# Two-branch attention layer with product-key routed experts and final normalization

A Trainium2 kernel in Tile, and a series of changes to it. Each change is traced through the code, then its result is given.

The kernel projects the input with three-term matmuls over high and low parts, runs two attention branches, gates and merges them, and routes every token to 16 product keys per head. The first `ND` tokens are computed densely: `u_products` runs over 128 blocks of experts, the Gelu results go to `h_d`, and a gate matrix built from one-hot products goes to `g_d`. The remaining tokens are served by `send`, which gathers one expert row per partition by indirect DMA, and `row_step`, which multiplies or accumulates that row on the Vector engine. The last phase multiplies the gated blocks into `acc`, adds the gathered sums and the residual, and normalizes the output. Ordering comes from tracked tile accesses and the slots of each tag, with manual NOSYNC edges that only steer the order of the schedule.

## The inputs

The reference program's inputs, by name, type and shape:

~~~text
x: float32 [1, 512, 2048]
positions: int32 [1, 512]
meta_tokens: float32 [16, 2048]
norm_mix_g: float32 [1, 2048]
w_in: float32 [1, 2048, 8256]
mla_q_norm_g: float32 [1, 512]
mla_w_uq: float32 [1, 512, 1536]
mla_kv_norm_g: float32 [1, 512]
mla_w_uk: float32 [1, 512, 1024]
mla_w_uv: float32 [1, 512, 1024]
w_branch_a: float32 [1, 1024, 2048]
w_branch_b: float32 [1, 1024, 2048]
w_out: float32 [1, 2048, 2048]
norm_ffn_g: float32 [1, 2048]
peer_w_q: float32 [1, 2048, 2048]
peer_sub_keys: float32 [1, 8, 2, 128, 128]
peer_u: float32 [1, 16384, 2048]
peer_v: float32 [1, 16384, 2048]
final_norm_g: float32 [2048]
~~~

## The kernel

This version passes the check below. Parts that the changes do not touch are left out, as marked.

~~~python
import math
from contextlib import ExitStack
import numpy as np
import concourse.bass as bass
import concourse.tile as tile
from concourse import mybir
F32 = mybir.dt.float32
F32R = mybir.dt.float32r
BF16 = mybir.dt.bfloat16
F16 = mybir.dt.float16
I32 = mybir.dt.int32
U32 = mybir.dt.uint32
AF = mybir.ActivationFunctionType
ALU = mybir.AluOpType
AX = mybir.AxisListType
PSUM = bass.MemoryType.PSUM
DRAM = bass.MemoryType.DRAM
NOSYNC = mybir.DependencyInfo(mybir.DependencyClass.NoSync, mybir.DependencyReason.DATA)
SYNC = mybir.DependencyInfo(mybir.DependencyClass.Sync, mybir.DependencyReason.DATA)
P = 128
D = 2048
KC = D // P
SEQ = 512
META = 16
LEN = SEQ + META
XW = 576
EPS = 1e-6
NEG = -1e30
H = 8
QL = 512
ROPE = 64
NK = 128
NE = NK * NK
TOPK = 16
TA = SEQ - P
NS = 128, 64
NB = sum(NS[1:])
ND = TA - NB
BO = [sum(NS[i + 1:]) for i in range(len(NS))]
BC = [slice(ND + BO[i], ND + BO[i] + n) for i, n in enumerate(NS)]
NT = 3
GRP = 4
TB, TH = 32, 16
NBT = -(-ND // TH)
GW = 32768.0
QM, QS = 3, 5
NG = NK // GRP
STAY = (6, 7)
STEPS = [[(g, q) for q in ((0, 1, 2) if i % 2 == 0 else (3, 4, 5)) for g in (i - 1, i) if 0 <= g < NG] +
         [(i, q) for q in STAY if i < NG] for i in range(NG + 1)]
BLOCKS = [b for step in STEPS for b in step]
assert len(set(BLOCKS)) == len(BLOCKS) == 8 * NG
IN_SPLITS = (512, 512, 64, 1024, 1024, 1024, D, D)
OFFS = np.cumsum((0,) + IN_SPLITS)
CONST = {}
MIXER_CONST = ("perm", "freq", "sign", "halfpi")
EARLY_CONST = ("tri", "neg")
# ... lines 58 to 84 left out
CONST_ARR = _constants()
MLA_MASK = np.zeros((4, LEN + SEQ), np.float32)
# ... lines 87 to 89 left out
SELECT = np.concatenate([np.arange(P)[:, None] * n // P == np.arange(n)[None, :] for n in NS[1:]], axis=1).astype(np.float32)
GAINS = {"mix": (0, 16), "q": (16, 20), "kv": (20, 24), "ffn": (24, 40), "fin": (40, 56)}
FRONT = []
# ... lines 93 to 113 left out
FIDX = {n: i for i, n in enumerate(FRONT)}
def _layout(x, positions, meta_tokens, norm_mix_g, w_in, mla_q_norm_g, mla_w_uq, mla_kv_norm_g,
# ... lines 116 to 121 left out
    def blk(w):
        n = w.shape[0] // P
        return np.ascontiguousarray(w.reshape(n, P, P).transpose(1, 0, 2)).reshape(P, n * P)
    def half(w, hf):
        return blk(w[hf * 1024:(hf + 1) * 1024])
    def tile_of(name, m, hf):
# ... lines 128 to 171 left out
    return {"front": front, "ut": c(ut), "vb": c(vb), "u": c(u), "v": c(v), "xt": c(xt),
            "pos": c(pos[None]), "gains": c(gains), "mla_mask": MLA_MASK, "select": SELECT, "const": CONST_ARR[0], "const_m": CONST_ARR[1], "const_e": CONST_ARR[2],
            "iota": c(np.broadcast_to(np.arange(P, dtype=np.float32), (P, P)))}
def _two_pi_pieces(scale):
    out, rest = [], 2.0 * math.pi * scale
    for _ in range(4):
        e = math.frexp(rest)[1]
        q = math.ldexp(math.floor(math.ldexp(rest, 11 - e)), e - 11)
        out.append(q)
        rest -= q
    return out
class Tail:
    def __init__(self, t, first):
        self.t, self.first = t, first
    def __getitem__(self, key):
        k, n = self.first + key[1].start // P, (key[1].stop - key[1].start) // P
        return self.t[:, k, SEQ - P:] if n == 1 else self.t[:, k:k + n, SEQ - P:]
def body(tc, nc, a, dbg=None):
    V, S, T, G, SP = nc.vector, nc.scalar, nc.tensor, nc.gpsimd, nc.sync
    top = ExitStack()
    cp = top.enter_context(tc.tile_pool(name="const", bufs=1, side="left"))
    wp = top.enter_context(tc.tile_pool(name="weights", bufs=3, side="left"))
    pp = top.enter_context(tc.tile_pool(name="psum", bufs=8, space=PSUM))
    dp = top.enter_context(tc.tile_pool(name="dram", bufs=1, space=DRAM))
    def ps_tile(name="ps"):
        return pp.tile([P, 512], F32, name=name, tag="ps")
    more = {"n": 0, "pool": None, "tails": None}
    def raw_half():
        return wp.tile([P, 1024], F32, name="wr", tag="wr", bufs=4)
    def wtile(src, eng=None, parts=False):
# ... lines 202 to 205 left out
        else:
            w_ = more["pool"] if more["pool"] is not None and more["n"] % 4 == 0 else wp
            hi = w_.tile([P, 1024], F32R, name="wh", tag="wh")
            lo = w_.tile([P, 1024], F32R, name="wl", tag="wl")
        def load(s):
            SP.dma_start(raw[:, s], src[:, s])
            r = raw[:, s].rearrange("p (k c) -> p k c", c=P) if isinstance(hi, Tail) else raw[:, s]
            more["last"] = S.activation(hi[:, s], r, AF.Copy)
            sub = (eng or V).tensor_sub(lo[:, s], r, hi[:, s].bitcast(F32))
            if eng is not G:
                more["lo"] = sub
# ... lines 217 to 219 left out
        return hi, lo
    def front(name, m=0, hf=0, eng=None, parts=False):
        return wtile(a["front"][FIDX[(name, m, hf)]], eng, parts)
    def mm3(ps, wh, wl, xh, xl, start, stop):
        T.matmul(ps, wl, xh, start=start, stop=False)
        T.matmul(ps, wh, xl, start=False, stop=False)
        T.matmul(ps, wh, xh, start=False, stop=stop)
    def split(hi, lo, src, eng=None):
        S.activation(hi, src, AF.Copy)
        (eng or V).tensor_sub(lo, src, hi.bitcast(F32))
    def dump(name, ap):
        if dbg is not None and name in dbg:
            SP.dma_start(dbg[name], ap)
    def ln_exp(after=None):
        ins = S.preload_act_table_set("natural_log_exp_and_others")
        if after is not None:
            tc.add_manual_dep(ins.ins, after.ins.name, NOSYNC, reason="after the last function of another set")
    ln_exp()
    gn = cp.tile([P, 56], F32, name="gn")
    SP.dma_start(gn, a["gains"])
    csts = [cp.tile([P, CONST_ARR[0].shape[1]], F32, name="cst")]
    def C(k):
        return csts[CONST[k][0]][:, CONST[k][1]:CONST[k][2]]
    def gain(k):
        return gn[:, GAINS[k][0]:GAINS[k][1]]
    ident, ones = C("ident"), C("ones")
    gates = dp.tile([2, KC, P, SEQ], F32, name="gates")
    ht_d = dp.tile([KC, P, SEQ], F32, name="ht_d")
    gwb_d = dp.tile([NB, P], F32, name="gwb_d")
    eob_d = dp.tile([NB, P], I32, name="eob_d")
    xn_d = dp.tile([NB, D], F32, name="xn_d")
    h_d = dp.tile([NG, P, GRP, ND], F32, name="h_d")
    g_d = dp.tile([NG, P, NBT, GRP, TH], F32, name="g_d")
    def rstd(out, ssq, n, dim, pool, tags=("rs_v", "rs_r", "rs_t"), bufs=None):
        w = n // (2 if n > 512 else 1)
        for c0 in range(0, n, w):
            ps = ps_tile()
            T.matmul(ps[:, :w], ones, ssq[:, c0:c0 + w], start=True, stop=True)
            if tags is None:
                v, r0, t = (x[:, :w] for x in pool)
            else:
                v = pool.tile([P, 512], F32, name="rs_v", tag=tags[0], bufs=bufs)
                r0 = pool.tile([P, 512], F32, name="rs_r", tag=tags[1], bufs=bufs)
                t = pool.tile([P, 512], F32, name="rs_t", tag=tags[2], bufs=bufs)
                v, r0, t = v[:, :w], r0[:, :w], t[:, :w]
            S.activation(t, ps[:, :w], AF.Ln, scale=1.0 / dim, bias=C("eps"))
            V.tensor_scalar(v, ps[:, :w], 1.0 / dim, EPS, ALU.mult, ALU.add)
            S.activation(r0, t, AF.Exp, scale=-0.5)
            V.tensor_mul(t, r0, r0)
            V.tensor_mul(t, t, v)
            V.tensor_scalar(t, t, -0.5, 1.5, ALU.mult, ALU.add)
            V.tensor_mul(out[:, c0:c0 + w], r0, t)
    mixer = ExitStack()
    mp = mixer.enter_context(tc.tile_pool(name="mixer", bufs=1, side="left"))
    csts.append(mp.tile([P, CONST_ARR[1].shape[1]], F32, name="cst_m"))
    tri_r = mp.tile([P, P], F32R, name="tri_r")
    ones_r = mp.tile([P, P], F32R, name="ones_r")
    bf = mp.tile([P, 2 * P], BF16, name="bf")
    ident_b, neg_b = bf[:, :P], bf[:, P:2 * P]
    cos_t = mp.tile([P, LEN], F32, name="cos_t")
    sin_t = mp.tile([P, LEN], F32, name="sin_t")
    yb = mp.tile([P, H, SEQ], F32, name="yb")
    low = ExitStack()
    lw = low.enter_context(tc.tile_pool(name="low", bufs=1, side="left", reuse_waits="tile"))
    cqs = lw.tile([P, 4, SEQ], F32, name="cqs")
    ckvs = lw.tile([P, 4, LEN], F32, name="ckvs")
    krs = lw.tile([P, LEN], F32, name="krs")
    stage = ExitStack()
    xp = stage.enter_context(tc.tile_pool(name="x", bufs=1, side="right"))
    xh = xp.tile([P, KC, XW], F32R, name="xh")[:, :, :LEN]
    xl = xp.tile([P, KC, XW], F32R, name="xl")[:, :, :LEN]
    rx = xp.tile([P, LEN], F32, name="rx")
    xp.tile([P, META], F32, name="pad_x")
    ssx = krs
    QC = [(META, SEQ)]
    KCOLS = [(0, 264), (264, 264)]
    def proj(name, m, cols):
        pss = [ps_tile() for _ in cols]
        for hf in range(2):
            wh, wl = front(name, m, hf)
            for k in range(8):
                kk = hf * 8 + k
                s = slice(k * P, (k + 1) * P)
                for ps, (c0, n) in zip(pss, cols):
                    mm3(ps[:, :n], wh[:, s], wl[:, s], xh[:, kk, c0:c0 + n], xl[:, kk, c0:c0 + n],
                        kk == 0, kk == KC - 1)
        return pss
    first = [ps_tile(), ps_tile()]
    with tc.tile_pool(name="load", bufs=3, side="right") as lp:
        nil = lp.tile([P, SEQ], BF16, name="nil", bufs=1)
# ... lines 310 to 313 left out
        def load_x(c):
            raw = lp.tile([P, LEN], F32, name="raw", bufs=KC)
            SP.dma_start(raw, a["xt"][c])
            more["xh"] = S.activation(xh[:, c], raw, AF.Copy, scale=gain("mix")[:, c:c + 1])
            more["xl"] = V.scalar_tensor_tensor(xl[:, c], raw, gain("mix")[:, c:c + 1], xh[:, c].bitcast(F32),
                                   ALU.mult, ALU.subtract)
            raws.append(raw)
# ... lines 321 to 336 left out
        for c, raw in enumerate(raws):
            sq = S.activation(ssx if c == 0 else raw, raw, AF.Square)
            tc.add_manual_dep(sq.ins, more["xh"].ins.name, NOSYNC, reason="after the parts")
            if c:
                add = V.tensor_add(ssx, ssx, raw)
                tc.add_manual_dep(add.ins, more["xl"].ins.name, NOSYNC, reason="after the parts")
# ... lines 343 to 346 left out
    ap_ = stage.enter_context(tc.tile_pool(name="sba", bufs=1, side="right"))
    csts.append(ap_.tile([P, 1344], F32, name="cst_e", tag="ex"))
# ... lines 349 to 352 left out
    def evac(dst, pss, cols):
        for ps, (c0, n) in zip(pss, cols):
            o = c0 - cols[0][0]
            ins = V.tensor_mul(dst[:, o:o + n], ps[:, :n], rx[:, c0:c0 + n])
        return ins
    def lora_sum(raw, n, tag):
        ssq = ap_.tile([P, LEN], F32, name="lssq", tag=tag, bufs=1)[:, :n]
        for m in range(4):
            if m == 0:
                G.tensor_mul(ssq, raw[:, m], raw[:, m])
            else:
                sq = ap_.tile([P, LEN], F32, name="lsq", tag="ex", bufs=1)[:, :n]
                G.tensor_mul(sq, raw[:, m], raw[:, m])
                G.tensor_add(ssq, ssq, sq)
        return ssq
    def lora_norm(raw, ssq, n, gk):
        r = ap_.tile([P, LEN], F32, name="lr", tag="ex", bufs=1)[:, :n]
        rstd(r, ssq, n, QL, ap_, ("spl", "vh", "vl"))
        for m in range(4):
            V.scalar_tensor_tensor(raw[:, m], raw[:, m], gain(gk)[:, m:m + 1], r, ALU.mult, ALU.mult)
# ... lines 373 to 381 left out
    SO = (0, 512, 912, 1184, 1328, 1344)
    SN = (512, 400, 272, 144, 16)
    SJ = (0, 112, 240, 368, 496)
    SG = ((0, (0,)), (512, (1,)), (912, (2, 3, 4)))
    kh = ap_.tile([P, 640], F32R, name="kh")
    kl = ap_.tile([P, 640], F32R, name="kl")
    vr = ap_.tile([P, 640], F32, name="vr")
# ... lines 389 to 393 left out
    def sb_q(h):
        qh = ap_.tile([P, SEQ], F32R, name="qh", bufs=2)
        ql = ap_.tile([P, SEQ], F32R, name="ql", bufs=2)
        qraw = vr[:, :SEQ]
        evac(qraw, proj("sq", h, QC), QC)
        split(qh, ql, qraw)
        qhl[h] = (qh, ql)
    def sb_k(h):
        kraw = ap_.tile([P, 1344], F32, name="kraw", tag="ex")[:, :LEN]
        evac(kraw, proj("sk", h, KCOLS), KCOLS)
        split(kh[:, :LEN], kl[:, :LEN], kraw)
    def sb_v(h):
        evac(vr, proj("sv", h, KCOLS), KCOLS)
    def sb_vt(h):
        vh = ap_.tile([P, 5, P], F32R, name="vh")
        vl = ap_.tile([P, 5, P], F32R, name="vl")
        for t0, n in ((0, 4), (4, 1)):
            ps = ps_tile()
            for j in range(n):
                T.transpose(ps[:, j * P:(j + 1) * P], vr[:, (t0 + j) * P:(t0 + j + 1) * P], ident)
            o = ps[:, :n * P].rearrange("p (j d) -> p j d", d=P)
            split(vh[:, t0:t0 + n], vl[:, t0:t0 + n], o)
        vhl[h] = (vh, vl)
    def sb_z(h):
        qh, ql = qhl.pop(h)
        zs = ap_.tile([P, 1344], F32, name="zs")
        ex = ap_.tile([P, 1344], F32, name="ex")
        sph = ap_.tile([P, 1344], F32R, name="sph")
        spl = ap_.tile([P, 1344], F32R, name="spl")
# ... lines 423 to 442 left out
        rsh = ap_.tile([P, 832], F32R, name="rsh")
        rsl = ap_.tile([P, 832], F32R, name="rsl")
# ... lines 445 to 447 left out
    def sb_c(h):
# ... lines 449 to 465 left out
        ah = ap_.tile([P, 1344], F32R, name="ah", tag="sph")
        al = ap_.tile([P, 1344], F32R, name="al", tag="spl")
# ... lines 468 to 482 left out
    def gate(n):
        for _ in range(n):
            m, gi = gate_todo.pop(0)
            gt = ap_.tile([P, SEQ], F32, name="gt")
            ev = evac(gt, proj(("ga", "gb")[gi], m, QC), QC)
            S.dma_start(gates[gi, m], gt)
    def rotary():
        pi_ = ap_.tile([P, LEN], I32, name="pi_", tag="zs", bufs=1)
        ang = ap_.tile([P, LEN], F32, name="ang", tag="ex", bufs=1)
        k1 = ap_.tile([P, LEN], F32, name="k1", tag="sph", bufs=1)
        k0 = ap_.tile([P, LEN], F32, name="k0", tag="spl", bufs=1)
# ... lines 494 to 544 left out
    yp = yap.enter_context(tc.tile_pool(name="ya", bufs=1, side="right", reuse_waits="tile"))
    yah = yp.tile([P, H, SEQ], F32R, name="yah")
    yal = yp.tile([P, H, SEQ], F32R, name="yal")
    yp.tile([P, 16], F32, name="pad_ya")
    stage = ExitStack()
    lp = stage.enter_context(tc.tile_pool(name="mla", bufs=1, side="right", reuse_waits="tile"))
    cqh = lp.tile([P, 4, SEQ], F32R, name="cqh")
    cql = lp.tile([P, 4, SEQ], F32R, name="cql")
    ckh = lp.tile([P, 4, LEN], F32R, name="ckh")
    ckl = lp.tile([P, 4, LEN], F32R, name="ckl")
    kx = lp.tile([P, LEN], F32R, name="kx")
    kt = lp.tile([P, LEN], F32R, name="kt")
# ... lines 557 to 559 left out
    def rope(raw, cols):
        for c0, n in cols:
            r = raw[:, c0 - cols[0][0]:c0 - cols[0][0] + n]
            ps = ps_tile()
            T.matmul(ps[:, :n], C("perm"), r, start=True, stop=True)
            V.tensor_mul(ps[:, :n], ps[:, :n], sin_t[:, c0:c0 + n])
            G.tensor_mul(r, r, cos_t[:, c0:c0 + n])
            V.tensor_add(r, r, ps[:, :n])
    A, B, M = slice(0, ROPE), slice(ROPE, P), slice(ROPE, ROPE + 4)
# ... lines 569 to 572 left out
    masks = lp.tile([P, 1344], F32, name="masks", tag="pt", bufs=2)
    G.dma_start(masks[M, :LEN + SEQ], a["mla_mask"])
    low.close()
    lq = stage.enter_context(tc.tile_pool(name="rotary", bufs=1, side="left", reuse_waits="tile"))
    qt = [lq.tile([P, SEQ], F32R, name=n) for n in ("qt0", "qt1")]
# ... lines 578 to 580 left out
    def values(hf):
        vnh = lp.tile([P, 5, 512], F32R, name="vnh")
        vnl = lp.tile([P, 5, 512], F32R, name="vnl")
# ... lines 584 to 596 left out
    def lora(w, j, xh_, xl_, cols):
        wh, wl = w
        pss = [ps_tile() for _ in cols]
        for k in range(4):
            s = slice(j * 512 + k * P, j * 512 + (k + 1) * P)
            for ps, (c0, n) in zip(pss, cols):
                mm3(ps[:, :n], wh[:, s], wl[:, s], xh_[:, k, c0:c0 + n], xl_[:, k, c0:c0 + n], k == 0, k == 3)
        return pss
    vn, qk, pts = {}, {}, {}
    PO = (0, 144, 416, 816, 1344)
    def mla_r(hf):
        w = front("uqr", hf)
        for j in range(2):
            (ps,) = lora(w, j, cqh, cql, [(0, SEQ)])
            raw = lq.tile([P, SEQ], F32, name="qrr", bufs=2)
            S.activation(raw, ps, AF.Copy)
            qr[2 * hf + j] = raw
    def mla_rope(hp):
        raw = qr.pop(hp)
        rope(raw, QC)
        qx = [lq.tile([P, SEQ], F32R, name="qx", bufs=4) for _ in range(2)]
        st = lq.tile([P, SEQ], F32R, name="st")
# ... lines 619 to 626 left out
    def mla_p(h):
# ... lines 628 to 630 left out
        qnh = lp.tile([P, SEQ], F32R, name="qnh", bufs=2)
        qnl = lp.tile([P, SEQ], F32R, name="qnl", bufs=2)
        knh = lp.tile([P, LEN], F32R, name="knh", bufs=2)
        knl = lp.tile([P, LEN], F32R, name="knl", bufs=2)
# ... lines 635 to 641 left out
    def mla_s(h):
# ... lines 643 to 645 left out
        pt = lp.tile([P, PO[4]], F32, name="pt", bufs=2)
        for i in range(4):
# ... lines 648 to 650 left out
            mx = lp.tile([P, 2], F32, name="mx", bufs=2)
            sm = lp.tile([P, 2], F32, name="sm", bufs=2)
            nb = lp.tile([P, 1], F32, name="nb", bufs=2)
# ... lines 654 to 676 left out
    def mla_y(h):
# ... lines 678 to 681 left out
        for b in (0, 4, 1, 2, 3, None):
            new = None
            if b is not None:
# ... lines 685 to 689 left out
                th = lp.tile([P, SEQ], F32R, name="th", bufs=2)
                tl_ = lp.tile([P, SEQ], F32R, name="tl_", bufs=2)
# ... lines 692 to 702 left out
    def run(*gens):
        gens = list(gens)
        while gens:
            for g in list(gens):
                if next(g, gens) is gens:
                    gens.remove(g)
# ... lines 709 to 725 left out
    sp2 = stage.enter_context(tc.tile_pool(name="branch", bufs=1, side="right"))
    ys = [(yah, yal)]
    for n, y in (("b", yb),):
        yh_ = sp2.tile([P, H, SEQ], F32R, name=f"yh_{n}")
        yl_ = sp2.tile([P, H, SEQ], F32R, name=f"yl_{n}")
# ... lines 731 to 735 left out
    bp = merge.enter_context(tc.tile_pool(name="merge", bufs=1, side="left"))
    mgh = bp.tile([P, KC, SEQ], F32R, name="mgh")
    mgl = bp.tile([P, KC, SEQ], F32R, name="mgl")
    for m in range(KC):
        acc = []
        for name, yh_, yl_, gi in (("wa", *ys[0], 0), ("wb", *ys[1], 1)):
            gt = sp2.tile([P, SEQ], F32, name="g2", bufs=4)
# ... lines 743 to 756 left out
    xp_ = top.enter_context(tc.tile_pool(name="natural", bufs=1, side="right"))
    xg = xp_.tile([P, D], F32, name="xg")
    xgb = xp_.tile([P, D], F32, name="xgb")
    hgp = hgs.enter_context(tc.tile_pool(name="hg", bufs=1, side="right"))
    hgh = hgp.tile([P, KC, SEQ], F32R, name="hgh")
    hgl = hgp.tile([P, KC, SEQ], F32R, name="hgl")
    rh_ = hgp.tile([P, SEQ], F32, name="rh_")
    gr_last = hgp.tile([P, 2, P], F32, name="gr_last")
    rcol = hgp.tile([P, 1], F32, name="rcol")
    rcolb = hgp.tile([P, 4], F32, name="rcolb")
    with tc.tile_pool(name="outp", bufs=2, side="right") as op:
        late = []
        def natural(m, gr):
            pt_ = ps_tile()
            for j, (x_, w) in enumerate(((xg, P), (xgb, NB))):
                T.transpose(pt_[:w, j * P:(j + 1) * P], gr[:, j, :w], ident)
                S.activation(x_[:w, m * P:(m + 1) * P], pt_[:w, j * P:(j + 1) * P], AF.Copy)
        for m in range(KC):
            xr = op.tile([P, SEQ], F32, name="xr", bufs=3)
# ... lines 776 to 786 left out
            if m == KC - 1:
                sq = op.tile([P, SEQ], F32, name="hsq")
# ... lines 789 to 792 left out
            if m < KC - 1:
                sq = rh_ if m == 0 else op.tile([P, SEQ], F32, name="hsq")
# ... lines 795 to 797 left out
            gr = op.tile([P, 2, P], F32, name="gr") if m < KC - 1 else gr_last
# ... lines 799 to 808 left out
    rp = rt.enter_context(tc.tile_pool(name="routes", bufs=1, side="left"))
    act = rp.tile([P, P], F32, name="act")
    gw_all = rp.tile([P, 4, P], F32, name="gw_all")
    eo = rp.tile([P, P], I32, name="eo")
    actb = rp.tile([P, NB], F32, name="actb")
    gwb = rp.tile([P, NB], F32, name="gwb")
    eob = rp.tile([P, NB], I32, name="eob")
    stage = ExitStack()
    rk = stage.enter_context(tc.tile_pool(name="rank", bufs=1, side="right"))
    lists = rk.tile([P, D], F32, name="lists")
    v1, i1 = (lists[:, c * D // 2:(c + 1) * D // 2].rearrange("p (t h k) -> p t h k", t=4, h=16) for c in range(2))
    i1 = i1.bitcast(U32)
    def top16(vals, idx, src, n):
        wk = rk.tile([P, NK], F32, name="wk")[:, :n]
        V.max(vals[:, :8], src)
        V.max_index(idx[:, :8], vals[:, :8], src)
        V.match_replace(wk, vals[:, :8], src, -3.0e38)
        V.max(vals[:, 8:], wk)
        V.max_index(idx[:, 8:], vals[:, 8:], wk)
    iota = C("iota")
    sh2 = [P, H, TOPK]
    er = rk.tile([P, P], I32, name="er")
    keys = {}
    def spread_rows():
        for (o, _), t0, n in zip(cuts, BO[1:], NS[1:]):
            for to, src in ((eob, eob_d), (gwb, gwb_d)):
                SP.dma_start(to[:, o:o + n], src[t0:t0 + n].rearrange("t (r k) -> (t r) k", r=P // n))
    cuts = [(sum(NS[1:i]), sum(NS[1:i + 1])) for i in range(1, len(NS))]
    def copies(dst, t0, n):
        SP.dma_start(dst, xn_d[t0:t0 + n, None, :].to_broadcast([n, P // n, D]))
    def route(ti, n, pool):
        shp = [P, 2, TOPK, TOPK]
        tv = pool.tile([P, H, TOPK], F32, name="tv", bufs=1)
        ef = keys[ti] = pool.tile([P, 2, H, TOPK], F32, name="ef", bufs=1)
        for h0 in range(0, H, n):
            hs = slice(2 * h0, 2 * (h0 + n))
            vv, ii = (t[:, ti, hs].rearrange("p (h c) k -> p h c k", c=2) for t in (v1, i1))
            i1f = pool.tile([P, 4, 2, TOPK], F32, name="i1f", bufs=1)[:, :n]
            V.tensor_copy(i1f, ii)
            cand = pool.tile([P, 512], F32, name="cand", bufs=1)[:, :n * 112].rearrange("p (h x) -> p h x", x=112)
# ... lines 849 to 852 left out
            step = pool.tile([P, 4, TOPK], F32, name="step", bufs=1)[:, :n]
# ... lines 854 to 856 left out
            tp = pool.tile([P, 4, TOPK], U32, name="tp", bufs=1)[:, :n]
# ... lines 858 to 860 left out
            pf, pb = (pool.tile([P, 4, TOPK], F32, name=x, bufs=1)[:, :n] for x in ("pf", "pb"))
            tmp = pool.tile([P, 512], F32, name="tmp", tag="cand", bufs=1)[:, :2 * n * TOPK]
# ... lines 863 to 872 left out
            for c, (place, table, op_) in enumerate(((pf, C("first"), ALU.is_ge), (pb, iota, ALU.is_equal))):
                for h in range(0, n, 2):
                    oh = pool.tile([P, 512], F32, name="oh", tag="cand", bufs=1).rearrange("p (h k a) -> p h k a", h=2, k=TOPK)
                    key = step[:, h:h + 2] if c == 0 else i1f[:, h:h + 2, 1]
                    V.tensor_tensor(oh, place[:, h:h + 2, :, None].to_broadcast(shp), table[:, None, None, :].to_broadcast(shp), op_)
                    yield
                    V.tensor_tensor(oh, oh, key[:, :, None, :].to_broadcast(shp), ALU.mult)
                    yield
                    V.reduce_sum(ef[:, c, h0 + h:h0 + h + 2], oh, axis=AX.X)
                    if ti == 3 and c and h == n - 2:
                        e_ = pool.tile([P, n, TOPK], F32, name="e_", bufs=1)
                        V.scalar_tensor_tensor(e_, ef[:, 0, h0:h0 + n], float(NK), ef[:, 1, h0:h0 + n], ALU.mult, ALU.add)
                        V.tensor_copy(eo[:, h0 * TOPK:(h0 + n) * TOPK], e_.rearrange("p h k -> p (h k)"))
                    yield
        gw = gw_all[:, ti].rearrange("p (h k) -> p h k", k=TOPK)
        V.tensor_tensor(gw, tv, tv[:, :, :1].to_broadcast(sh2), ALU.subtract)
        S.activation(gw, gw, AF.Exp)
        sm = pool.tile([P, H], F32, name="gsum", bufs=1)
# ... lines 891 to 893 left out
        if ti == NT - 1:
            e_ = pool.tile([P, H, TOPK], F32, name="e_", bufs=1)
            V.scalar_tensor_tensor(e_, ef[:, 0], float(NK), ef[:, 1], ALU.mult, ALU.add)
            V.tensor_copy(er, e_.rearrange("p h k -> p (h k)"))
            b0 = ND - (NT - 1) * P
            SP.dma_start(eob_d, er[b0:])
            SP.dma_start(gwb_d, gw_all[b0:, NT - 1])
    early = route(3, 2, rk)
    NR = sum(NS)
    slots = [[(i, k) for k in range(n)] for i, n in enumerate(NS)]
    NU = 210
    todo = [("u", *s) for i in range(2) for s in slots[i]] + [("v", *s) for i in range(2) for s in slots[i]]
    PACE = (0, 14, 60, 124, NK - 0.5), (11, 28, 99, 204.5, NU)
    PACE_V = (0, 64, 488), (0, 20, 2 * NR - NU)
    OWN = NU - 9
    xs, ys = [xg, xgb, lists, lists], [xg, xgb]
    acts = [act] + [actb[:, a:b] for a, b in cuts]
    gws = [gw_all[:, 3]] + [gwb[:, a:b] for a, b in cuts]
    eos = [eo] + [eob[:, a:b] for a, b in cuts]
    rcols = [rcol] + [rcolb[:, j:j + 1] for j in range(len(cuts))]
    gs = {"sent": 0, "done": 0, "pool": None, "gated": False, "six": None, "third": False, "x": 1, "rows": None, "vi": None}
    rows = {}
    def send():
        n = gs["sent"]
        src, part, k = todo[n]
        if gs["gated"] and gs["six"] is None:
            gs["six"] = n
        if gs["vi"] is None:
            tag = "rows"
        elif n < OWN and gs["six"] is not None:
            tag = ("rows", "hin", "gin", "rows", "hin", "gin", "rows")[(n - gs["six"]) % 7]
        else:
            tag = ("rows", "hin")[n % 5 % 2] if n < OWN else "rows"
        if tag != "rows":
            row = gs["vi"].tile([P, D], F32, name="row", tag=tag)
        elif gs["pool"] is not None and n % 4 == 0:
            row = gs["pool"].tile([P, D], F32, name="row", bufs=1)
        else:
            row = gs["rows"].tile([P, D], F32, name="row")
        G.indirect_dma_start(out=row, out_offset=None, in_=a[src],
                             in_offset=bass.IndirectOffsetOnAxis(ap=eos[part][:, k:k + 1], axis=0))
        rows[n] = row
        gs["sent"] += 1
    def row_step(mark, lead):
        n = gs["done"]
        while gs["sent"] < min(len(todo), n + lead):
            send()
        (src, part, k), row = todo[n], rows.pop(n)
        w = acts[part][:, k:k + 1]
        if src == "u":
            assert part < 2 or gs["x"] == part
            ins = V.scalar_tensor_tensor(row, row, 1.0, xs[part], ALU.mult, ALU.mult, accum_out=w)
        else:
            y = ys[min(part, 2)]
            if part > 1:
                row = row.rearrange("p (c d) -> p c d", d=P)
            if k == 0:
                ins = V.tensor_scalar(y, row, w, None, ALU.mult)
            else:
                ins = V.scalar_tensor_tensor(y, row, w, y, ALU.mult, ALU.add)
        tc.add_manual_dep(ins.ins, mark.ins.name, NOSYNC, reason="keeps the gathers spread")
        gs["done"] += 1
        if src == "u" and k == NS[part] - 1:
            S.activation(acts[part], acts[part], AF.Gelu, scale=rcols[part])
            V.tensor_mul(acts[part], acts[part], gws[part])
    def u_products(e, beside=lambda hf: None):
        ps = ps_tile()
        for hf in range(2):
            wh, wl = wtile(a["ut"][2 * e + hf])
            for kc in range(8):
                s = slice(kc * P, (kc + 1) * P)
                kk = hf * 8 + kc
                mm3(ps[:, :ND], wh[:, s], wl[:, s], hgh[:, kk, :ND], hgl[:, kk, :ND], kk == 0, kk == KC - 1)
            beside(hf)
        return ps
    normed = ExitStack()
    xn = normed.enter_context(tc.tile_pool(name="normed", bufs=KC, side="left"))
    with tc.tile_pool(name="score", bufs=2, side="right") as sp_:
        raws = []
        def raw_in():
            t = xn.tile([P, ND], F32, name="xn")
            G.dma_start(t, ht_d[len(raws)][:, :ND])
            raws.append(t)
        sk = {}
        def scores(hc, qh, ql):
            ps = ps_tile()
            skh, skl = sk["now"]
            s = slice(hc % 8 * P, (hc % 8 + 1) * P)
            for ti in range(4):
                t = slice(ti * P, (ti + 1) * P)
                mm3(ps[:, t], qh[:, t], ql[:, t], skh[:, s], skl[:, s], True, True)
            sc = sp_.tile([P, 4, NK], F32, name="sc")
            S.activation(sc, ps.rearrange("p (t n) -> p t n", n=NK), AF.Copy)
            for ti in (3, 2, 0, 1):
                top16(v1[:, ti, hc], i1[:, ti, hc], sc[:, ti], NK)
            if hc % 4 == 3:
                for _ in range(10):
                    next(early, None)
# ... lines 992 to 995 left out
        for hc in range(16):
# ... lines 997 to 1005 left out
            qh = sp_.tile([P, SEQ], F32R, name="pqh")
            ql = sp_.tile([P, SEQ], F32R, name="pql")
            qf = sp_.tile([P, SEQ], F32, name="qf")
            if hc == 0:
                for hf in range(2):
                    wq[1, hf] = front("wq", 1, hf)
                for m in range(KC):
                    V.scalar_tensor_tensor(raws[m], raws[m], gain("ffn")[:, m:m + 1], rh_[:, :ND], ALU.mult, ALU.mult)
            if hc == 1:
                for m in range(KC):
                    split(hgh[:, m, :ND], hgl[:, m, :ND], raws[m])
                normed.close()
                gs["rows"] = rt.enter_context(tc.tile_pool(name="rows", bufs=3, side="left"))
            V.tensor_mul(qf, ps, rh_)
            if hc == 0:
                natural(*last_natural)
                S.dma_start(xn_d, xgb[:NB])
            split(qh, ql, qf)
            late.append((hc, qh, ql))
            if hc == 1:
                V.memset(rh_[:, :ND], 1.0)
            if hc == 4:
                pt_ = ps_tile()
                rr = sp_.tile([P, 4, NK], F32, name="sc")
                T.transpose(pt_[:, :P], rh_[:, TA:], ident)
                for j, (t, n) in enumerate(zip(BC[1:], NS[1:])):
                    V.tensor_copy(rr[:, j].rearrange("p (t r) -> p t r", r=P // n), rh_[:, t, None].to_broadcast([P, n, P // n]))
                    T.transpose(pt_[:, (j + 1) * P:(j + 2) * P], rr[:, j], ident)
                V.tensor_copy(rcol, pt_[:, :1])
                for j in range(len(NS) - 1):
                    V.tensor_copy(rcolb[:, j:j + 1], pt_[:, (j + 1) * P:(j + 1) * P + 1])
            if hc:
                scores(*late.pop(0))
            if hc == 1:
                copies(xgb, BO[1], NS[1])
            if hc % 8 == 0:
                wr_ = raw_half()
                skh = sp_.tile([P, 1024], F32R, name="skh", bufs=1)
                skl = sp_.tile([P, 1024], F32R, name="skl", bufs=1)
                SP.dma_start(wr_, a["front"][FIDX[("sub", hc // 8, 0)]])
                split(skh, skl, wr_)
                sk["now"] = (skh, skl)
            if hc == 4:
                for _ in range(3):
                    send()
            if hc > 4:
                row_step(more["lo"], 3)
        ahead = u_products(0)
        scores(*late.pop(0))
    vi = rt.enter_context(tc.tile_pool(name="vi", bufs=2, side="left"))
    gs["vi"] = vi
    def hin_tile():
        return vi.tile([P, D], F32, name="hin", tag="hin")[:, :GRP * ND].rearrange("p (j t) -> p j t", t=ND)
    up = stage.enter_context(tc.tile_pool(name="up", bufs=2, side="left"))
    gb = {}
    iota_f = raw_half()[:, :P]
    SP.dma_start(iota_f, a["iota"])
    iota_b = gr_last[:, 0].bitcast(F16).rearrange("p (k t) -> p k t", t=2)
    S.activation(iota_b, iota_f[:, :, None].to_broadcast([P, P, 2]), AF.Copy)
    keys_b = gr_last[:, 1].bitcast(F16).rearrange("p (c t) -> p c t", c=2)
    more_oh = up.tile([P, 2, 2, P, 2], F16, name="more_oh", bufs=1)
    ohs = [x[:, i] for x in (rh_.bitcast(F16).rearrange("p (i c k t) -> p i c k t", i=2, c=2, t=2), more_oh) for i in range(2)]
    wos = up.tile([P, 4, 2, P, 2], F16, name="wos", bufs=1)
    piece = more_oh.rearrange("p i c k t -> p (i c k t)")[:, :P]
    wt_low = er.bitcast(F32)
    def after_gelu(ins):
        if "gelu" in more:
            tc.add_manual_dep(ins.ins, more["gelu"].ins.name, NOSYNC, reason="not before its block")
    def gates_of(ti):
        ef = keys[ti]
        ps = ps_tile()
        for j, src in enumerate((ef[:, 0].rearrange("p h k -> p (h k)"), ef[:, 1].rearrange("p h k -> p (h k)"),
                                 gw_all[:, ti])):
            T.transpose(ps[:, j * P:(j + 1) * P], src, ident)
        S.activation(keys_b, ps[:, :2 * P].rearrange("p (c t) -> p c t", c=2), AF.Copy)
        w, rest = ps[:, 2 * P:3 * P], ps[:, 3 * P:]
        V.tensor_scalar(piece, w, GW, None, ALU.mult)
        wt = gw_all[:, ti], wt_low
        V.tensor_copy(wt[0], piece)
        V.scalar_tensor_tensor(rest, w, GW, wt[0], ALU.mult, ALU.subtract)
        V.tensor_copy(piece, rest)
        V.tensor_copy(wt[1], piece)
        yield
        n = min(P, ND - ti * P)
        m = n // 2
        for p in range(m + 5):
            q0 = p - 4
            if q0 >= 0 and q0 % 2 == 0 and q0 < m:
                bank = ps_tile()
                for q in range(q0, min(q0 + 2, m)):
                    for t in range(2):
                        o = ((q - q0) * 2 + t) * P
                        for c in (1, 0):
                            T.matmul(bank[:, o:o + P], ohs[q % 4][:, 1, :, t], wos[:, q % 4, c, :, t],
                                     start=c == 1, stop=c == 0)
                banks.append((bank, ti * P + 2 * q0, min(4, n - 2 * q0)))
            if p < m:
                V.tensor_tensor(ohs[p % 4], keys_b[:, :, None, 2 * p:2 * p + 2].to_broadcast([P, 2, P, 2]),
                                iota_b[:, None].to_broadcast([P, 2, P, 2]), ALU.is_equal)
            yield
            gate_out()
            if p < m:
                for t in range(2):
                    for c in range(2):
                        after_gelu(S.activation(wos[:, p % 4, c, :, t], ohs[p % 4][:, 0, :, t], AF.Copy,
                                                scale=wt[c][:, 2 * p + t:2 * p + t + 1]))
    banks = []
    def gate_out(hold=3):
        for _ in range(min(2, len(banks))):
            if banks[0][1] % TB == 0 and len(banks) < hold:
                return
            ps, tok, w = banks.pop(0)
            b, o = tok // TB, tok % TB
            if o == 0:
                gb["now"] = [vi.tile([P, TB // TH, NK // 2, TH], F32, name="gb", tag="gin") for _ in range(2)]
            for hf, half in enumerate(gb["now"]):
                after_gelu(S.activation(half[:, o // TH, :, o % TH:o % TH + w],
                                        ps.rearrange("p (t f i) -> p f i t", t=4, f=2)[:, hf, :, :w], AF.Copy,
                                        scale=1.0 / GW))
                if (o + w) % TH == 0 or tok + w == ND:
                    G.dma_start(g_d[hf * NG // 2:(hf + 1) * NG // 2, :, tok // TH].rearrange("g p j t -> p g (j t)"),
                                half[:, o // TH].rearrange("p (g j) t -> p g (j t)", j=GRP))
    routed = []
    def routing():
        for ti in (2, 0, 1):
            yield from route(ti, 4, rk)
            routed.append(ti)
            while routed:
                yield
# ... lines 1135 to 1150 left out
    def group_g(g):
        gt = vi.tile([P, D], F32, name="gin", tag="gin")[:, :NBT * GRP * TH]
        gt = gt.rearrange("p (b j t) -> p b j t", j=GRP, t=TH)
        SP.dma_start(gt, g_d[g])
        return gt
    held = {}
    def group_in(g):
        if g not in held:
            ht = hin_tile()
            SP.dma_start(ht, h_d[g])
            held[g] = [ht, group_g(g)]
    def follows(ins, what):
        tc.add_manual_dep(ins.ins, more["lo"].ins.name, NOSYNC, reason=what)
    def gated(h, g):
        n = ND // TH
        q = h[:, :, :n * TH].rearrange("p j (b t) -> p b j t", t=TH)
        follows(V.tensor_mul(q, q, g[:, :n]), "not before its loads are due")
    def rows_due(pos):
        while gs["done"] < np.interp(pos, PACE[0], PACE[1]):
            n = gs["done"]
            row_step(more["lo"], 7 if gs["six"] is not None and gs["six"] + 5 <= n < OWN - 7 else 5 if n < OWN - 5 else 3)
    more["tails"] = [(Tail(hgh, k), Tail(hgl, k)) for k in (0, 8)]
    for e in range(NK):
        g = e // GRP
        if e == NK // 2:
            spread_rows()
        if e == NK - 4:
            assert next(steps, steps) is steps and next(gate_steps, steps) is steps
            assert gs["done"] >= OWN
            group_in(0)
        def beside(hf):
            next(gate_steps, None)
            if hf == 0:
                rows_due(e)
            for _ in range(hf if e < 8 else 1 if e < 24 or e % 2 else hf):
                if next(steps, steps) is steps and not gs["third"]:
                    gs["third"] = True
# ... lines 1188 to 1193 left out
        hb = up.tile([P, ND], F32, name="hb")
        more["gelu"] = S.activation(hb, ps[:, :ND], AF.Gelu)
        S.dma_start(h_d[g][:, e % GRP], hb)
        if e == NK - 2:
            gated(*held[0])
            parts = {0: [vi.tile([P, D], F32R, name=x, tag=t)[:, :GRP * ND].rearrange("p (j t) -> p j t", t=ND)
                         for x, t in (("vah", "gin"), ("val", "hin"))]}
            split(*parts[0], held.pop(0)[0])
        if e == NK - 1:
            group_in(1)
        rows_due(e + 0.5)
    assert gs["done"] == NU
    more["tails"] = None
    stage.close()
    hgs.close()
    fin = ExitStack()
    ap2 = fin.enter_context(tc.tile_pool(name="acc", bufs=1, side="right", reuse_waits="tile"))
    vp = fin.enter_context(tc.tile_pool(name="vp", bufs=2, side="left", reuse_waits="tile"))
    more["pool"] = fin.enter_context(tc.tile_pool(name="weights_v", bufs=1, side="left", reuse_waits="tile"))
    acc = ap2.tile([P, KC, SEQ], F32, name="acc")
    select = ap2.tile([P, NB], F32, name="select")
    SP.dma_start(select, a["select"])
    def gather_sums(y, cols, sel):
        n = cols.stop - cols.start
        for c0 in range(0, KC, 8):
            ps = ps_tile()
            for c in range(8):
                T.matmul(ps[:, c * n:(c + 1) * n], y(c0 + c), sel, start=True, stop=True)
            V.tensor_add(acc[:, c0:c0 + 8, cols], acc[:, c0:c0 + 8, cols],
                         ps[:, :8 * n].rearrange("p (c t) -> p c t", t=n))
    def group_split(g):
        parts[g] = [vp.tile([P, GRP, ND], F32R, name=x, bufs=3) for x in ("vah", "val")]
        split(*parts[g], held.pop(g)[0])
    n = 0
    gs["pool"] = vp
    ssf = ap2.tile([P, SEQ], F32, name="ssf")
    rf = ap2.tile([P, SEQ], F32, name="rf")
    def fin_add(c, t0, t1, first):
        t = slice(t0, t1)
        sq = ssf if first else vp.tile([P, SEQ], F32, name="fsq", bufs=1)
        S.activation(sq[:, t], acc[:, c, t], AF.Square)
        if not first:
            V.tensor_add(ssf[:, t], ssf[:, t], sq[:, t])
    def fin_out(t0, t1):
        sc = vp.tile([P, D], F32, name="sc", tag="row", bufs=1).rearrange("p (k t) -> p k t", t=SEQ)
        rstd(rf[:, t0:t1], ssf[:, t0:t1], t1 - t0, D, [sc[:, k] for k in range(3)], None)
        for c0, n in ((0, 1), (1, 2), (3, 3), (6, 3), (9, 3), (12, 2), (14, 1), (15, 1)):
            for c in range(c0, c0 + n):
                V.scalar_tensor_tensor(acc[:, c, t0:t1], acc[:, c, t0:t1], gain("fin")[:, c:c + 1],
                                       rf[:, t0:t1], ALU.mult, ALU.mult)
            SP.dma_start(a["out"][c0:c0 + n, :, t0:t1].rearrange("k p t -> p k t"), acc[:, c0:c0 + n, t0:t1])
    banks_of, begun, done = {}, {STAY[0] * 2 + c for c in range(4)}, []
    def residual(c, dst, t):
        ld = S.dma_start(dst, ht_d[c][:, t])
        tc.add_manual_dep(ld.ins, more["last"].ins.name, NOSYNC, reason="keeps the loads spread")
    at = 0
    for i, step in enumerate(STEPS):
# ... lines 1251 to 1261 left out
        for qi, (g, q8) in enumerate(step):
# ... lines 1263 to 1266 left out
            if qi == 0 and 3 <= i < 15:
                hres = vp.tile([P, ND], F32, name="hres", bufs=1)
                residual(i - 3, hres, slice(0, ND))
                residual(i - 3, acc[:, i - 3, ND:TA], slice(ND, TA))
            if qi == 0 and 15 <= i < 19:
                residual(i - 3, acc[:, i - 3, :TA], slice(0, TA))
            if qi in (0, 3) and 21 <= i < 29:
                c = 2 * (i - 21) + qi // 3
                residual(c, acc[:, c, TA:], slice(TA, SEQ))
            if qi == 6 and 3 <= i < 15:
                follows(V.tensor_add(acc[:, i - 3, :ND], acc[:, i - 3, :ND], hres), "not before its load is due")
            if i + 1 < NG and qi == (QS if i else 4):
                group_split(i + 1)
                if i + 2 < NG:
# ... lines 1281 to 1312 left out
def kernel(**inputs):
# ... lines 1314 to 1317 left out
    aps = {k: nc.dram_tensor(k, v.shape, mybir.dt.from_np(v.dtype), kind="ExternalInput").ap()
           for k, v in arrays.items()}
    aps["out"] = nc.dram_tensor("out", (KC, P, SEQ), F32, kind="ExternalOutput").ap()
# ... lines 1321 to 1326 left out
~~~

## The check

Each version is built for the chip and then run in the instruction-level simulator with its race detector on. The run must end, and the outputs must be finite and agree with the reference within bounds. A version can fail by a data race (a PSUM bank conflict among them), a semaphore race, a deadlock, NaN or inf, wrong values, a read of memory that it has not written, or a refusal by the build. The simulator fills memory that was never written with NaN and refuses most reads of bytes that still belong to an earlier tile. Tile gives a tile its slot at its first write; tiles of one tag take their slots in the order in which the code first writes them, while other ready work may be reordered; a deadlock over slots is found when the kernel is built.

## Change 1, to the kernel above

~~~diff
--- before.py
+++ after.py
@@ -1028,11 +1028,11 @@
                 pt_ = ps_tile()
                 rr = sp_.tile([P, 4, NK], F32, name="sc")
                 T.transpose(pt_[:, :P], rh_[:, TA:], ident)
-                for j, (t, n) in enumerate(zip(BC[1:], NS[1:])):
+                for j, (t, n) in enumerate(zip((BC[1], BC[0]), NS[1:])):
                     V.tensor_copy(rr[:, j].rearrange("p (t r) -> p t r", r=P // n), rh_[:, t, None].to_broadcast([P, n, P // n]))
                     T.transpose(pt_[:, (j + 1) * P:(j + 2) * P], rr[:, j], ident)
                 V.tensor_copy(rcol, pt_[:, :1])
-                for j in range(len(NS) - 1):
+                for j in range(2):
                     V.tensor_copy(rcolb[:, j:j + 1], pt_[:, (j + 1) * P:(j + 1) * P + 1])
             if hc:
                 scores(*late.pop(0))
~~~

The change pairs the widths in `NS[1:]` with the tuple `(BC[1], BC[0])` instead of `BC[1:]`, and copies columns of `pt_` into `rcolb` for two values of `j` instead of `len(NS) - 1`. Two things are to be checked: whether each slice that the `zip` yields matches its width and part, and whether every column of `pt_` copied into `rcolb` has been written by a transpose.

`NS` is `128, 64`, so `ND` is 320, `BC[1]` is the slice 320 to 384 and `BC[0]` is 384 to 512. `NS[1:]` holds the single width 64, and `zip` stops with its shorter input. It yields only `(BC[1], 64)`, which is the right slice for part 1, and `BC[0]` is never taken.

Two transposes write `pt_`: one fills columns 0 to 127 from `rh_[:, TA:]`, and the one for `j` = 0 fills columns 128 to 255. The copy loop now takes `j` = 0 and `j` = 1. The first reads column 128, which is written. The second reads column `(j + 1) * P` = 256, which no instruction has written in this tile. `ps_tile` reuses eight slots of tag `ps`, so those bytes still belong to an earlier tile, and the simulator refuses the read.

On a chip nothing would be harmed. The Trainium skill's PSUM page says that nothing resets the data, so stale numbers would land in `rcolb[:, 1:2]`, and `rcols` takes only `len(cuts)` = 1 column.

Verdict: it reads memory that it has not written, or goes out of bounds.

Result: the version read memory that it had not written, or went out of bounds.

~~~text
RuntimeError: Attempt to read data for psum tensor ps_11220 (id: 370) accessed memory that's potentially conflicting with
  - ps_10702 (line 197, 
~~~

## Change 2, to the kernel above

This one passes the check and is taken as given; later changes start from it.

~~~diff
--- before.py
+++ after.py
@@ -33,7 +33,7 @@
 NE = NK * NK
 TOPK = 16
 TA = SEQ - P
-NS = 128, 64
+NS = 128, 32, 16, 8
 NB = sum(NS[1:])
 ND = TA - NB
 BO = [sum(NS[i + 1:]) for i in range(len(NS))]
@@ -901,9 +901,11 @@
     early = route(3, 2, rk)
     NR = sum(NS)
     slots = [[(i, k) for k in range(n)] for i, n in enumerate(NS)]
-    NU = 210
-    todo = [("u", *s) for i in range(2) for s in slots[i]] + [("v", *s) for i in range(2) for s in slots[i]]
-    PACE = (0, 14, 60, 124, NK - 0.5), (11, 28, 99, 204.5, NU)
+    NU = 200
+    todo = [("u", *s) for i in range(3) for s in slots[i]]
+    todo += [("v", *s) for s in slots[0][:NU - NR]] + [("u", *s) for s in slots[3]]
+    todo += [("v", *s) for s in slots[3] + slots[0][NU - NR:NU - NR + 44] + slots[2] + slots[0][NU - NR + 44:] + slots[1]]
+    PACE = (0, 14, 60, 124, NK - 0.5), (11, 26, 94, 194.5, NU)
     PACE_V = (0, 64, 488), (0, 20, 2 * NR - NU)
     OWN = NU - 9
     xs, ys = [xg, xgb, lists, lists], [xg, xgb]
@@ -953,6 +955,9 @@
                 ins = V.scalar_tensor_tensor(y, row, w, y, ALU.mult, ALU.add)
         tc.add_manual_dep(ins.ins, mark.ins.name, NOSYNC, reason="keeps the gathers spread")
         gs["done"] += 1
+        if gs["done"] == sum(NS[:3]) + 8:
+            gs["x"] = 3
+            copies(lists, BO[3], NS[3])
         if src == "u" and k == NS[part] - 1:
             S.activation(acts[part], acts[part], AF.Gelu, scale=rcols[part])
             V.tensor_mul(acts[part], acts[part], gws[part])
@@ -1118,6 +1123,9 @@
             b, o = tok // TB, tok % TB
             if o == 0:
                 gb["now"] = [vi.tile([P, TB // TH, NK // 2, TH], F32, name="gb", tag="gin") for _ in range(2)]
+                if ND - tok < TH:
+                    for half in gb["now"]:
+                        V.memset(half[:, 0, :, ND - tok:], 0.0)
             for hf, half in enumerate(gb["now"]):
                 after_gelu(S.activation(half[:, o // TH, :, o % TH:o % TH + w],
                                         ps.rearrange("p (t f i) -> p f i t", t=4, f=2)[:, hf, :, :w], AF.Copy,
@@ -1165,6 +1173,8 @@
         n = ND // TH
         q = h[:, :, :n * TH].rearrange("p j (b t) -> p b j t", t=TH)
         follows(V.tensor_mul(q, q, g[:, :n]), "not before its loads are due")
+        q = h[:, :, n * TH:]
+        follows(V.tensor_mul(q, q, g[:, n, :, :ND - n * TH]), "not before its loads are due")
     def rows_due(pos):
         while gs["done"] < np.interp(pos, PACE[0], PACE[1]):
             n = gs["done"]
@@ -1184,7 +1194,8 @@
                 rows_due(e)
             for _ in range(hf if e < 8 else 1 if e < 24 or e % 2 else hf):
                 if next(steps, steps) is steps and not gs["third"]:
-                    gs["third"] = True
+                    gs["third"], gs["x"] = True, 2
+                    copies(lists, BO[2], NS[2])
         if e == 0:
             ps = ahead
             for hf in range(2):
@@ -1211,7 +1222,9 @@
     vp = fin.enter_context(tc.tile_pool(name="vp", bufs=2, side="left", reuse_waits="tile"))
     more["pool"] = fin.enter_context(tc.tile_pool(name="weights_v", bufs=1, side="left", reuse_waits="tile"))
     acc = ap2.tile([P, KC, SEQ], F32, name="acc")
+    ys.append(acc[:, :, TA:])
     select = ap2.tile([P, NB], F32, name="select")
+    last_sums = ap2.tile([P, KC, NS[3]], F32, name="last_sums")
     SP.dma_start(select, a["select"])
     def gather_sums(y, cols, sel):
         n = cols.stop - cols.start
@@ -1270,6 +1283,16 @@
                 residual(i - 3, acc[:, i - 3, ND:TA], slice(ND, TA))
             if qi == 0 and 15 <= i < 19:
                 residual(i - 3, acc[:, i - 3, :TA], slice(0, TA))
+            if (i, qi) == (5, 0):
+                assert NU + NS[3] < gs["done"] and gs["sent"] < NU + NS[3] + 44
+                ps = ps_tile()
+                for c in range(KC):
+                    T.matmul(ps[:, c * NS[3]:(c + 1) * NS[3]], acc[:, c, TA:], select[:, cuts[2][0]:], start=True, stop=True)
+                V.tensor_copy(last_sums, ps[:, :KC * NS[3]].rearrange("p (c t) -> p c t", t=NS[3]))
+            if (i, qi) == (20, 0):
+                assert gs["done"] > NU + NS[3] + 44 + NS[2]
+                gather_sums(lambda c: acc[:, c, TA:], BC[2], select[:, cuts[1][0]:cuts[1][1]])
+                V.tensor_add(acc[:, :, BC[3]], acc[:, :, BC[3]], last_sums)
             if qi in (0, 3) and 21 <= i < 29:
                 c = 2 * (i - 21) + qi // 3
                 residual(c, acc[:, c, TA:], slice(TA, SEQ))
~~~

## Change 3, on top of change 2

~~~diff
--- before.py
+++ after.py
@@ -1050,17 +1050,12 @@
                 SP.dma_start(wr_, a["front"][FIDX[("sub", hc // 8, 0)]])
                 split(skh, skl, wr_)
                 sk["now"] = (skh, skl)
-            if hc == 4:
-                for _ in range(3):
-                    send()
-            if hc > 4:
-                row_step(more["lo"], 3)
         ahead = u_products(0)
         scores(*late.pop(0))
     vi = rt.enter_context(tc.tile_pool(name="vi", bufs=2, side="left"))
-    gs["vi"] = vi
     def hin_tile():
         return vi.tile([P, D], F32, name="hin", tag="hin")[:, :GRP * ND].rearrange("p (j t) -> p j t", t=ND)
+    rw = rt.enter_context(tc.tile_pool(name="rows", bufs=3, side="left"))
     up = stage.enter_context(tc.tile_pool(name="up", bufs=2, side="left"))
     gb = {}
     iota_f = raw_half()[:, :P]
@@ -1072,7 +1067,7 @@
     ohs = [x[:, i] for x in (rh_.bitcast(F16).rearrange("p (i c k t) -> p i c k t", i=2, c=2, t=2), more_oh) for i in range(2)]
     wos = up.tile([P, 4, 2, P, 2], F16, name="wos", bufs=1)
     piece = more_oh.rearrange("p i c k t -> p (i c k t)")[:, :P]
-    wt_low = er.bitcast(F32)
+    wt_low = up.tile([P, P], F32, name="wt_low", bufs=1)
     def after_gelu(ins):
         if "gelu" in more:
             tc.add_manual_dep(ins.ins, more["gelu"].ins.name, NOSYNC, reason="not before its block")
~~~

The change drops the gathers and row steps from the score loop, leaves `gs["vi"]` at `None`, opens a second pool `rows` as `rw`, and gives `wt_low` its own tile. Two things are to be checked: whether `wt_low` keeps each token tile's values until their last reader, and whether every row that `send` requests ahead of `row_step` can get a slot.

`wt_low` is one `[P, P]` tile in `up`, which stays open until `stage.close()`. `V.tensor_copy(wt[1], piece)` fills it before the first `yield` of a `gates_of` body. Its readers are the activations into `wos` with `c` = 1, which take columns `2 * p + t` as scale, so `m` trips of two cover all `n` tokens. The same line of a later body is the next writer, and it is held for the readers that the code places before it. `er`, written by `route` for token tile 2 and read by the DMA into `eob_d`, no longer shares these bytes.

With `gs["vi"]` at `None`, rows come from the three slots of `gs["rows"]` until `gs["pool"]` is set, and from then on `send` takes the same path as before the change; `rw` hands out no tile. `rows_due(0)` calls for eleven products with a lead of 5. Gathers 0 to 2 take the slots, and gathers 3 and 4 wait. Product 0 needs gather 0 and `xg`, nothing from gather 3, and ready work may pass a waiting gather. It runs and frees the slot for gather 3. Gather `n + 3` waits for product `n`, which waits for gather `n` and for work placed before it, so no circle closes. A lead of 7 only adds waiting gathers.

Verdict: it passes the check.

Result: the version passed the check.

## Change 4, on top of change 2

~~~diff
--- before.py
+++ after.py
@@ -879,11 +879,11 @@
                     V.tensor_tensor(oh, oh, key[:, :, None, :].to_broadcast(shp), ALU.mult)
                     yield
                     V.reduce_sum(ef[:, c, h0 + h:h0 + h + 2], oh, axis=AX.X)
-                    if ti == 3 and c and h == n - 2:
-                        e_ = pool.tile([P, n, TOPK], F32, name="e_", bufs=1)
-                        V.scalar_tensor_tensor(e_, ef[:, 0, h0:h0 + n], float(NK), ef[:, 1, h0:h0 + n], ALU.mult, ALU.add)
-                        V.tensor_copy(eo[:, h0 * TOPK:(h0 + n) * TOPK], e_.rearrange("p h k -> p (h k)"))
                     yield
+            if ti == 3:
+                e_ = pool.tile([P, n, TOPK], F32, name="e_", bufs=1)
+                V.scalar_tensor_tensor(e_, ef[:, 0, h0:h0 + n], float(NK), ef[:, 1, h0:h0 + n], ALU.mult, ALU.add)
+                V.tensor_copy(eo[:, h0 * TOPK:(h0 + n) * TOPK], e_.rearrange("p h k -> p (h k)"))
         gw = gw_all[:, ti].rearrange("p (h k) -> p h k", k=TOPK)
         V.tensor_tensor(gw, tv, tv[:, :, :1].to_broadcast(sh2), ALU.subtract)
         S.activation(gw, gw, AF.Exp)
@@ -1072,7 +1072,7 @@
     ohs = [x[:, i] for x in (rh_.bitcast(F16).rearrange("p (i c k t) -> p i c k t", i=2, c=2, t=2), more_oh) for i in range(2)]
     wos = up.tile([P, 4, 2, P, 2], F16, name="wos", bufs=1)
     piece = more_oh.rearrange("p i c k t -> p (i c k t)")[:, :P]
-    wt_low = er.bitcast(F32)
+    wt_low = up.tile([P, P], F32, name="wt_low", bufs=1)
     def after_gelu(ins):
         if "gelu" in more:
             tc.add_manual_dep(ins.ins, more["gelu"].ins.name, NOSYNC, reason="not before its block")
@@ -1123,9 +1123,6 @@
             b, o = tok // TB, tok % TB
             if o == 0:
                 gb["now"] = [vi.tile([P, TB // TH, NK // 2, TH], F32, name="gb", tag="gin") for _ in range(2)]
-                if ND - tok < TH:
-                    for half in gb["now"]:
-                        V.memset(half[:, 0, :, ND - tok:], 0.0)
             for hf, half in enumerate(gb["now"]):
                 after_gelu(S.activation(half[:, o // TH, :, o % TH:o % TH + w],
                                         ps.rearrange("p (t f i) -> p f i t", t=4, f=2)[:, hf, :, :w], AF.Copy,
~~~

The change moves the computation of `eo` in `route` behind the loop over `c`, gives `wt_low` its own tile in `up`, and removes the memset of the `gb` padding. Two things are to be checked: whether the DMA into `g_d` reads only written bytes of each `gb` tile, and whether the columns of `eo` are written before the gathers from `send` that read them.

`ND` is 328, so the last `gb` pair opens at token 320, and the activations fill places 0 to 7 of `half[:, 0]`. The DMA into `g_d` reads all 16 places, so without the memset eight are unwritten. That breaks the simulator's rule, though `gated` uses only `:ND - n * TH`, eight places.

`early` is `route(3, 2, rk)`, and `scores` advances it ten calls when `hc % 4 == 3`. In the version it starts from, the first ten calls must issue the first `eo` write, because the three `send()` calls at `hc == 4` follow. They must not enter the second trip of `h0`, whose `V.tensor_copy(i1f, ii)` reads index rows 4 to 7, still to be filled. The write stood just before the trip's last `yield`, so the tenth call stops there.

Now the write stands behind that `yield` and belongs to the eleventh call, made in `scores` for 7. The gathers at `hc == 4` read `eo` columns 0 to 2 with nothing written. This read is met first, since `vi` opens only after the score loop. A chip would gather by stray indices.

Verdict: it reads memory that it has not written, or goes out of bounds.

Result: the version read memory that it had not written, or went out of bounds.

~~~text
RuntimeError: Attempt to read data for sbuf tensor eo_10643 (id: 1170) accessed memory that's potentially conflicting with
  - mgh_8206 (line 737, 
~~~

## Change 5, on top of change 2

~~~diff
--- before.py
+++ after.py
@@ -1123,9 +1123,6 @@
             b, o = tok // TB, tok % TB
             if o == 0:
                 gb["now"] = [vi.tile([P, TB // TH, NK // 2, TH], F32, name="gb", tag="gin") for _ in range(2)]
-                if ND - tok < TH:
-                    for half in gb["now"]:
-                        V.memset(half[:, 0, :, ND - tok:], 0.0)
             for hf, half in enumerate(gb["now"]):
                 after_gelu(S.activation(half[:, o // TH, :, o % TH:o % TH + w],
                                         ps.rearrange("p (t f i) -> p f i t", t=4, f=2)[:, hf, :, :w], AF.Copy,
~~~

The change removes the memset that zeroed the token places past `ND` in the last pair of `gb` tiles. Two things are to be checked: whether every element of `half[:, o // TH]` that the last DMA into `g_d` reads has been written in that tile, and whether `gated` multiplies only by those elements of the last block that belong to tokens below `ND`.

`ND` is 328 and a `gb` tile is `[P, 2, 64, 16]`. Token tile 2 has `n` = 72, so its last two banks start at tokens 320 and 324 with `w` = 4. Token 320 gives `o` = 0 and opens a new pair. The activations fill places 0 to 3 and then 4 to 7 of `half[:, 0]`. After the second, `tok + w == ND` holds, and `G.dma_start` into `g_d` reads `half[:, o // TH]`, all 64 × 16 elements per partition. Places 8 to 15, half of them, have no writer. Tag `gin` has two slots, and the pairs opened at tokens 256 and 288 used both before, so these bytes still belong to an earlier `gb` tile. The simulator refuses the DMA's read.

`gated` takes `n = ND // TH` = 20 whole blocks and then `g[:, n, :, :ND - n * TH]`, which is places 0 to 7 of block 20. The stale places travel through `g_d` into the group's tile and meet no multiply. Only the simulator's rule is broken; a chip would give the same output.

Verdict: it reads memory that it has not written, or goes out of bounds.

Result: the version read memory that it had not written, or went out of bounds.

~~~text
RuntimeError: Attempt to read data for sbuf tensor gb_16961 (id: 1917) accessed memory that's potentially conflicting with
  - gb_15681 (line 1125, 
~~~
